# Three-kind attention trunk: gated heads, output projection, residual and layer norm

A Trainium2 kernel in Tile, and a series of changes to it. Each change is traced through the code, then its result is given.

The kernel projects 512 tokens into sixteen heads (stick-breaking, differential and forgetting), gates the attended heads, applies the output projection and finishes with a scaled residual and layer norm. Operands are split into high and low float32r parts so that three TensorE matmuls stand for one float32 product, and all but the first two weight units use a seven-product block scheme over pairs of heads. `tick()` advances a unit clock, and `at_unit` hooks the loading, scoring, transposing and evacuation steps between the projection matmuls, which `pin` keeps in program order. SBUF is shared by tags: `raw`, `t4`, `t2` and `t1` carry weights, the `kx` slots carry activations, and `wk` gives seven scratch slots of 2 KiB. Dependencies on tiles and the release of slots order the engines, and the pool `at` closes before `fin` opens for the layer norm.

## The inputs

The reference program's inputs, by name, type and shape:

~~~text
x: float32 [1, 512, 2048]
w_in: float32 [1, 2048, 8198]
b_f: float32 [1, 6]
diff_lambda: float32 [1, 4, 64]
diff_subln_g: float32 [1, 128]
w_out: float32 [1, 2048, 2048]
ln_g: float32 [1, 2048]
ln_b: float32 [1, 2048]
~~~

## The kernel

This version passes the check below.

~~~python
import math
from contextlib import ExitStack
import concourse.bass as bass
import concourse.tile as tile
from concourse import mybir
from concourse._compat import with_exitstack
from concourse.masks import make_identity
F32 = mybir.dt.float32
F32R = mybir.dt.float32r
AF = mybir.ActivationFunctionType
ALU = mybir.AluOpType
AX = mybir.AxisListType
P = 128
S = 512
D = 2048
NT = S // P
NK = D // P
KC = 2
HD = 128
NF, NS, ND = 6, 6, 4
FW, SW, DW = NF * HD, NS * HD, ND * HD
O_FQ, O_FK, O_FV, O_FG = 0, FW, 2 * FW, 3 * FW
O_SQ = 4 * FW
O_SK, O_SV, O_SG = O_SQ + SW, O_SQ + 2 * SW, O_SQ + 3 * SW
O_DQ = O_SQ + 4 * SW
O_DK, O_DV, O_DG = O_DQ + DW, O_DQ + 2 * DW, O_DQ + 3 * DW
O_FF = O_DQ + 4 * DW
BIG = 1.0e30
ALPHA = 2.0 ** 0.25
LAM_INIT = 0.8 - 0.6 * math.exp(-0.3 * 0)
LN_EPS = 1e-5
SUB_EPS = 1e-5
PSUM = bass.MemoryType.PSUM
ORDER = list(range(NF, NF + NS + ND)) + list(range(NF))
def head_cols(h):
    if h < NF:
        base, w, j = 0, FW, h
    elif h < NF + NS:
        base, w, j = O_SQ, SW, h - NF
    else:
        base, w, j = O_DQ, DW, h - NF - NS
    return tuple(base + i * w + j * HD for i in range(4))
def runs(cols):
    out = []
    for i, c in enumerate(cols):
        if out and out[-1][1] + out[-1][2] == c:
            out[-1][2] += HD
        else:
            out.append([i * HD, c, HD])
    return out
NRES = 3
AHEAD = 2
T0 = 32
TU = 16
PAIRS = [(ORDER[2 * p], ORDER[2 * p + 1]) for p in range(NK // 2)]
SEVEN = (1, 6, 5, 7, 2, 4, 3)
BANK = {1: ("a", 0), 6: ("a", 1), 5: ("b", 0), 7: ("b", 1), 2: ("c", 0), 4: ("c", 1), 3: ("d", 0)}
H2 = S // 2
SECOND = [60] * 7 + [55]
@with_exitstack
def trunk(ctx, tc, x, xt, w_first, w_in, w_ff, b_f, lam_p, subln_g, w_out, ln_g, ln_b, out):
    nc = tc.nc
    V, A, G, T = nc.vector, nc.scalar, nc.gpsimd, nc.tensor
    xf = x[0]
    of = out[0]
    const = ctx.enter_context(tc.tile_pool(name="const", bufs=1))
    wpool = ctx.enter_context(tc.tile_pool(name="wpool", bufs=2))
    kx = ctx.enter_context(tc.tile_pool(name="kx", bufs=1))
    dram = ctx.enter_context(tc.tile_pool(name="dram", bufs=1, space=bass.MemoryType.DRAM))
    ps_p = ctx.enter_context(tc.tile_pool(name="ps_p", bufs=1, space=PSUM))
    ps_a = ctx.enter_context(tc.tile_pool(name="ps_a", bufs=1, space=PSUM))
    def psL(name):
        return ps_a.tile([P, 512], F32, tag="L", bufs=2, name=name)
    def psT(name):
        return ps_a.tile([P, 512], F32, tag="T", bufs=1, name=name)
    def psO(name):
        return ps_a.tile([P, 512], F32, tag="O", bufs=1, name=name)
    pin = tc.keep_in_program_order
    def mm(ps, lhs, rhs, start, stop):
        pin(T.matmul(ps, lhs, rhs, start=start, stop=stop))
    def transpose(dst, src, idt):
        pin(T.transpose(dst, src, idt))
    def mm3(ps, ah, al, bh, bl, first, last, part=None):
        if part in (None, 0):
            mm(ps, ah, bh, first, False)
        if part in (None, 1):
            mm(ps, ah, bl, False, False)
        if part in (None, 2):
            mm(ps, al, bh, False, last)
    def low(lo, src, hi):
        V.tensor_tensor(out=lo, in0=src, in1=hi.bitcast(F32), op=ALU.subtract)
    def split(hi, lo, src, scale=None):
        if scale is None:
            A.copy(hi, src)
            low(lo, src, hi)
        else:
            A.activation(hi, src, AF.Copy, scale=scale)
            V.scalar_tensor_tensor(out=lo, in0=src, scalar=scale, in1=hi.bitcast(F32),
                                   op0=ALU.mult, op1=ALU.subtract)
    NJ = NK // KC
    NU = 4 * len(PAIRS)
    chunks = [("f", 0, j) for j in range(NJ)]
    chunks += [("u", u, j) for u in range(2, NU) for j in range(NK // 4)]
    N_OUT = len(chunks)
    chunks += [("o", g, j) for g in range(4) for j in range(NJ)]
    ready = {}
    RES = N_OUT + 3 * NJ + NRES
    def raw_tile(name, shape):
        return wpool.tile(shape, F32, tag="raw", bufs=3, name=name)
    def part_tiles(name, shape, tag="t4"):
        return tuple(wpool.tile(shape, F32R, tag=f"{tag}{s}", bufs=2, name=f"w{s}{name}") for s in "hl")
    def load_chunk(n):
        kind, g, j = chunks[n]
        if kind == "u":
            raw = raw_tile(f"raw{n}", [P, 4, 256])
            nc.sync.dma_start(raw, w_in[g - 2, j])
            ready[n] = seven(n, raw)
            return
        raw = raw_tile(f"raw{n}", [P, KC, 512])
        if kind == "f":
            nc.sync.dma_start(raw, w_first[j])
        else:
            nc.sync.dma_start(raw, w_out[g, j])
        if n >= RES or n % 3 == 2:
            ready[n] = []
            for k in range(KC):
                if n < RES:
                    hi, lo = part_tiles(f"{n}_{k}", [P, 512], "t2")
                elif slots_left:
                    hi, lo = kx_pair(slots_left.pop(0), [P, 512], f"w{n}_{k}")
                else:
                    hi, lo = [fin.tile([P, 512], F32R, name=f"w{n}_{k}{s}") for s in "hl"]
                ready[n].append((hi, lo))
                pin(A.copy(hi, raw[:, k]))
                pin(V.tensor_tensor(out=lo, in0=raw[:, k], in1=hi.bitcast(F32), op=ALU.subtract))
        else:
            parts = part_tiles(n, [P, KC, 512])
            split(*parts, raw)
            ready[n] = [tuple(t[:, k] for t in parts) for k in range(KC)]
    def seven(n, raw):
        fa = part_tiles(f"a{n}", [P, 4, P], "t2")
        split(*fa, raw[:, :, :P])
        fd = part_tiles(f"d{n}", [P, 2, P], "t1")
        split(*fd, raw[:, 2:4, P:])
        V.tensor_tensor(out=raw[:, 0:2].rearrange("p k (b c) -> p k b c", b=2),
                        in0=raw[:, :, P:].rearrange("p (b k) c -> p k b c", b=2),
                        in1=raw[:, 0:2].rearrange("p k (b c) -> p k b c", b=2), op=ALU.subtract)
        V.tensor_tensor(out=raw[:, 2:4, P:], in0=raw[:, 2:4, P:], in1=raw[:, 0:2, :P], op=ALU.subtract)
        V.tensor_tensor(out=raw[:, 2:4, :P], in0=raw[:, 2:4, :P], in1=raw[:, 2:4, P:], op=ALU.subtract)
        ft = part_tiles(f"t{n}", [P, 4, 256])
        split(*ft, raw)
        return {1: [f[:, 0:2] for f in fa], 2: [f[:, 2:4] for f in fa], 3: fd,
                5: [f[:, 0:2, :P] for f in ft], 7: [f[:, 0:2, P:] for f in ft],
                6: [f[:, 2:4, P:] for f in ft], 4: [f[:, 2:4, :P] for f in ft]}
    def load_late(dst, src):
        pin(nc.sync.dma_start(dst, src))
    events = {}
    clock = [0]
    def at_unit(u, fn):
        events.setdefault(u, []).append(fn)
    def tick():
        for fn in events.pop(clock[0], ()):
            fn()
        clock[0] += 1
    def load_ahead(n):
        if n + AHEAD < len(chunks) and n + AHEAD not in ready:
            load_chunk(n + AHEAD)
    ident = const.tile([P, P], F32, name="ident")
    make_identity(nc, ident)
    ones32 = const.tile([P, P], F32, name="ones32")
    V.memset(ones32, 1.0)
    warm = psO("warm")
    def warm_up(n):
        for _ in range(n):
            mm(warm[:, :P], ones32, ones32, True, True)
    warm_up(5)
    onesr = const.tile([P, P], F32R, name="onesr")
    V.tensor_copy(onesr, ones32)
    xh, xl = {}, {}
    xa, xb, xs = {}, {}, {}
    slots = []
    def x_slot(name):
        tags = (f"h{len(slots)}", f"l{len(slots)}")
        slots.append(tags)
        return tags
    def kx_pair(tags, shape, name):
        return tuple(kx.tile(shape, F32R, tag=t, name=f"{name}{s}") for t, s in zip(tags, "hl"))
    for j in range(NK // 4):
        xa[j] = kx_pair(x_slot(j), [P, 2, H2], f"xa{j}")
        for kt in (4 * j + 2, 4 * j + 3):
            xh[kt], xl[kt] = kx_pair(x_slot(j), [P, S], f"x{kt}")
        xs[j] = [kx_pair(x_slot(j), [P, 2, H2], f"xs{j}_{s}") for s in range(4)]
    def x_parts(kt):
        j, i = divmod(kt, 4)
        if kt in xh:
            return [(slice(0, S), xh[kt], xl[kt])]
        return [(slice(0, H2), xa[j][0][:, i], xa[j][1][:, i]),
                (slice(H2, S), xb[j][0][:, i], xb[j][1][:, i])]
    slots_left = slots[NK:]
    mh, ml = {}, {}
    mixd = dram.tile([NK, P, S], F32, name="mixd")
    cd = dram.tile([NF, S], F32, name="cd")
    qkd = dram.tile([2 * len(PAIRS), P, S], F32, name="qkd")
    with ExitStack() as actx:
        at = actx.enter_context(tc.tile_pool(name="at", bufs=1))
        def wk(name, dt=F32):
            return at.tile([P, S], dt, tag="wk", bufs=7, name=name)
        def st(name):
            return at.tile([P, 1], F32, tag="st", bufs=24, name=name)
        xraw = {}
        for j in range(NK // 4):
            tags = (("g0", "g1"), ("mx", "cb"), ("vh0", "vl0"), ("vh1", "vl1"))[j]
            xb[j] = tuple(at.tile([P, 2, H2], F32R, tag=tag, name=f"xb{j}{s}") for s, tag in zip("hl", tags))
        def load_x(n):
            xraw[n] = at.tile([P, 2, S], F32, tag=("ptl", "pth")[n % 2], bufs=1, name=f"xr{n}")
            if n > 0:
                nc.sync.dma_start(xraw[n], xt[n])
        def split_x(n, ks=(0, 1)):
            j, i = divmod(n, 2)
            for k in ks:
                for cs, hi, lo in x_parts(4 * j + 2 * k + i):
                    split(hi, lo, xraw[n][:, k, cs])
        def x_sums(n):
            j, i = divmod(n, 2)
            r = xraw.pop(n)
            a11, a21, a12, a22 = r[:, 0, :H2], r[:, 0, H2:], r[:, 1, :H2], r[:, 1, H2:]
            s = raw_tile(f"s{n}", [P, 4, H2])
            G.tensor_tensor(out=s[:, 0], in0=a21, in1=a22, op=ALU.add)
            G.tensor_tensor(out=s[:, 1], in0=a11, in1=a21, op=ALU.subtract)
            G.tensor_tensor(out=s[:, 2], in0=s[:, 0], in1=a11, op=ALU.subtract)
            G.tensor_tensor(out=s[:, 3], in0=a12, in1=s[:, 2], op=ALU.subtract)
            for m in range(4):
                split(xs[j][m][0][:, i], xs[j][m][1][:, i], s[:, m])
        lam = const.tile([P, 1], F32, name="lam")
        g8 = const.tile([P, 1], F32, name="g8")
        def constants():
            lp = wk("lp")[:, :256].rearrange("p (a b) -> p a b", a=4)
            load_late(lp, lam_p[0].rearrange("a b -> (a b)").partition_broadcast(P))
            lpp = wk("lpp")[:, :128].rearrange("p (a b) -> p a b", a=2)
            V.tensor_mul(lpp, lp[:, 0::2, :], lp[:, 1::2, :])
            ls = const.tile([P, 2], F32, name="ls")
            V.tensor_reduce(out=ls, in_=lpp, op=ALU.add, axis=AX.X)
            le = const.tile([P, 2], F32, name="le")
            A.activation(le, ls, AF.Exp)
            V.tensor_sub(lam, le[:, 0:1], le[:, 1:2])
            V.tensor_scalar_add(lam, lam, LAM_INIT)
            load_late(g8, subln_g.rearrange("a d -> d a"))
            V.tensor_scalar_mul(g8, g8, 1.0 - LAM_INIT)
        ncq = const.tile([P, NT, NF], F32, name="ncq")
        ff = {}
        def ff_start():
            wf = wk("wf")[:, :NK * NF].rearrange("p (a b) -> p a b", a=NK)
            load_late(wf, w_ff)
            bfc = at.tile([NF, 1], F32, name="bfc")
            load_late(bfc, b_f.rearrange("a h -> h a"))
            wfs = at.tile([P, NK, 32 + NF], F32R, tag="e", bufs=1, name="wfs")
            wz = at.tile([P, NK // 2, 32 + NF], F32, tag="wk", bufs=7, name="wz")
            V.memset(wz, 0.0)
            for i in range(2):
                V.tensor_copy(wfs[:, i * NK // 2:(i + 1) * NK // 2], wz)
            split(wfs[:, :, :NF], wfs[:, :, 32:], wf)
            ff.update(w=wfs, b=bfc)
        def ff_products(k0):
            wfs = ff["w"]
            if k0 == 0:
                ff["ps"] = psO("ffps")
            ps = ff["ps"]
            for kt in ff["order"][k0:k0 + 4]:
                for cs, hi, lo in x_parts(kt):
                    first = kt == ff["order"][0]
                    if first:
                        mm(ps[:32 + NF, cs], wfs[:, kt, :], hi, True, False)
                    mm(ps[:NF, cs], wfs[:, kt, :NF], lo, False, False)
                    if not first:
                        mm(ps[:32 + NF, cs], wfs[:, kt, :], hi, False,
                           kt == ff["order"][-1] and cs.stop == S)
            if k0 + 4 < NK:
                return
            u = wk("ffu")[:NF]
            A.activation(u, ps[:NF], AF.Identity, bias=ff["b"])
            V.tensor_tensor(out=u, in0=u, in1=ps[32:32 + NF], op=ALU.add)
            e = wk("ffe")[:NF]
            A.activation(e, u, AF.Abs)
            A.activation(e, e, AF.Exp, scale=-1.0)
            A.activation(e, e, AF.Ln, bias=1.0)
            V.scalar_tensor_tensor(out=e, in0=u, scalar=0.0, in1=e, op0=ALU.min, op1=ALU.subtract)
            c = wk("ffc")[:NF]
            V.tensor_tensor_scan(out=c, data0=e, data1=e, initial=0.0, op0=ALU.add, op1=ALU.min)
            nc.sync.dma_start(cd, c)
            ff["c"] = c
        ff["order"] = [kt for kt in range(NK) if kt in xh] + [kt for kt in range(NK) if kt not in xh]
        def ff_end():
            c = ff["c"]
            pc = psT("cqps")
            for i in range(NT):
                transpose(pc[:, i * NF:(i + 1) * NF], c[:, i * P:(i + 1) * P], ident[:NF, :NF])
            A.activation(ncq.rearrange("p i h -> p (i h)"), pc[:, :NT * NF], AF.Copy, scale=-1.0)
        qs, ks, vt, mixed = {}, {}, {}, {}
        def evac_qk(h, is_q, src):
            fox, sb = h < NF, NF <= h < NF + NS
            scale = HD ** -0.5 if sb else (-(HD ** -0.5) if fox else -((HD // 2) ** -0.5))
            if not (fox or sb):
                evac_diff(h, is_q, src, scale)
                return
            d, nm = (qs, "q") if is_q else (ks, "k")
            hi = at.tile([P, S], F32R, tag=f"{nm}h", name=f"{nm}h{h}")
            lo = at.tile([P, S], F32R, tag=f"{nm}l", name=f"{nm}l{h}")
            split(hi, lo, src, scale if is_q else None)
            d[h] = (hi, lo)
        def evac_diff(h, is_q, ps, scale):
            top, bot = slice(0, 64), slice(64, P)
            if is_q:
                a = at.tile([P, S], F32R, tag="qh", name=f"qa{h}")
                b = at.tile([P, S], F32R, tag="ql", name=f"qb{h}")
                for tl, hr, lr in ((a, top, bot), (b, bot, top)):
                    A.activation(tl[hr], ps[hr], AF.Copy, scale=scale)
                    V.scalar_tensor_tensor(out=tl[lr], in0=ps[hr], scalar=scale,
                                           in1=tl[hr].bitcast(F32), op0=ALU.mult, op1=ALU.subtract)
                qs[h] = (a, b)
            else:
                a = at.tile([P, S], F32R, tag="kh", name=f"ka{h}")
                b = at.tile([P, S], F32R, tag="kx", name=f"kb{h}")
                lo = at.tile([P, S], F32R, tag="kl", name=f"kl{h}")
                for tl, hr, lr in ((a, top, bot), (b, bot, top)):
                    A.copy(tl[hr], ps[hr])
                    V.tensor_tensor(out=lo[hr], in0=ps[hr], in1=tl[hr].bitcast(F32), op=ALU.subtract)
                for tl, hr, lr in ((a, top, bot), (b, bot, top)):
                    V.tensor_copy(tl[lr], tl[hr].bitcast(F32))
                ks[h] = (a, b, lo)
        def evac_later(p, is_q, src):
            i, u = 0 if is_q else 1, 64 * p + SECOND[p] - (4 if is_q else 3)
            nc.gpsimd.dma_start(qkd[2 * p + i], src)
            back = {}
            def load():
                back[0] = wk(f"{'qk'[i]}c{p}")
                nc.gpsimd.dma_start(back[0], qkd[2 * p + i])
            at_unit(u - 5, load)
            at_unit(u, lambda: evac_qk(PAIRS[p][1], is_q, back[0]))
        def evac_v(h, s, c):
            pt = psL(f"vp{h}")
            for kb in range(NT):
                transpose(pt[:, kb * P:(kb + 1) * P], c[:, kb * P:(kb + 1) * P], ident)
            hi = at.tile([P, NT, HD], F32R, tag=f"vh{s}", name=f"vh{h}")
            lo = at.tile([P, NT, HD], F32R, tag=f"vl{s}", name=f"vl{h}")
            split(hi, lo, pt.rearrange("p (kb d) -> p kb d", d=HD))
            vt[h] = (hi, lo)
        def silu(h, c):
            e = wk(f"ge{h}")
            A.activation(e, c, AF.Abs)
            A.activation(e, e, AF.Exp, scale=-1.0)
            A.activation(e, e, AF.Ln, bias=1.0)
            V.scalar_tensor_tensor(out=e, in0=c, scalar=0.0, in1=e, op0=ALU.min, op1=ALU.subtract)
            A.activation(e, e, AF.Exp)
            G.tensor_tensor(out=c, in0=c, in1=e, op=ALU.mult)
            gt[h] = c
            if h in mixed:
                gate(h)
        gt = {}
        def gate(h):
            mx = mixed[h]
            kt = ORDER.index(h)
            if kt < NK - 2:
                G.tensor_tensor(out=mx, in0=mx, in1=gt[h], op=ALU.mult)
                nc.sync.dma_start(mixd[kt], mx)
            else:
                V.tensor_mul(mx, mx, gt[h])
                into_slot(kt, mx)
        def into_slot(kt, src):
            mh[kt], ml[kt] = kx_pair(slots[kt], [P, S], f"m{kt}")
            split(mh[kt], ml[kt], src)
        def load_mix(kt):
            mr = wk(f"mr{kt}")
            nc.scalar.dma_start(mr, mixd[kt])
            into_slot(kt, mr)
        pt_of, o_of = {}, {}
        def qk_block(ps, h, i):
            n = (i + 1) * P
            bs = slice(i * P, (i + 1) * P)
            (qh, ql), (kh, kl) = qs[h], ks[h]
            mm3(ps[:, :n], qh[:, bs], ql[:, bs], kh[:, :n], kl[:, :n], True, True)
        def qk_diff(ps, h, i):
            n = (i + 1) * P
            bs = slice(i * P, (i + 1) * P)
            for c in range(2):
                mm(ps[c][:, :n], qs[h][c][:, bs], ks[h][c][:, :n], True, False)
            for c in range(2):
                rows = slice(64 * c, 64 * c + 64)
                mm(ps[c][:, :n], qs[h][c][rows, bs], ks[h][2][rows, :n], False, True)
        def softmax_exp(ps, dt_, i, nm):
            n = (i + 1) * P
            u = wk(f"u{nm}")
            m = st(f"m{nm}")
            V.tensor_tensor_reduce(out=u[:, :n], in0=ps[:, :n], in1=dt_, op0=ALU.add, op1=ALU.min,
                                   scale=1.0, scalar=3.0e38, accum_out=m)
            sm = st(f"s{nm}")
            A.activation(u[:, :n], u[:, :n], AF.Exp, bias=m, scale=-1.0, accum_out=sm)
            r = st(f"r{nm}")
            V.reciprocal(r, sm)
            return u, r
        def fox_weights(h, i, aux):
            n = (i + 1) * P
            nm = f"{h}_{i}"
            if i == 0:
                aux["cb"] = at.tile([P, S], F32, tag="cb", bufs=1, name=f"cb{h}")
                nc.gpsimd.dma_start(aux["cb"], cd[h].partition_broadcast(P))
            dt_ = wk(f"d{nm}")
            A.activation(dt_[:, :n], aux["cb"][:, :n], AF.Identity, bias=ncq[:, i, h:h + 1])
            G.affine_select(out=dt_[:, i * P:n], in_=dt_[:, i * P:n], pattern=[[-1, P]], base=0,
                            channel_multiplier=1, compare_op=ALU.is_ge, fill=BIG)
            ps = psL(f"l{nm}")
            qk_block(ps, h, i)
            p, r = softmax_exp(ps, dt_[:, :n], i, nm)
            A.mul(p[:, :n], p[:, :n], r)
            return p
        def sb_weights(h, i, aux):
            n = (i + 1) * P
            nm = f"{h}_{i}"
            ps = psL(f"l{nm}")
            qk_block(ps, h, i)
            z = ps[:, :n]
            e = wk(f"e{nm}")
            ev = e[:, :n]
            A.activation(ev, z, AF.Abs)
            A.activation(ev, ev, AF.Exp, scale=-1.0)
            A.activation(ev, ev, AF.Ln, bias=1.0)
            V.scalar_tensor_tensor(out=ev, in0=z, scalar=0.0, in1=ev, op0=ALU.max, op1=ALU.add)
            G.affine_select(out=e[:, i * P:n], in_=e[:, i * P:n], pattern=[[-1, P]], base=-1,
                            channel_multiplier=1, compare_op=ALU.is_ge, fill=0.0)
            rv = wk(f"rs{nm}")
            V.tensor_tensor_scan(out=rv[:, :n][:, ::-1], data0=ev[:, ::-1], data1=ev[:, ::-1],
                                 initial=0.0, op0=ALU.add, op1=ALU.max)
            V.tensor_tensor(out=rv[:, :n], in0=z, in1=rv[:, :n], op=ALU.subtract)
            G.affine_select(out=rv[:, i * P:n], in_=rv[:, i * P:n], pattern=[[-1, P]], base=-1,
                            channel_multiplier=1, compare_op=ALU.is_ge, fill=-BIG)
            A.activation(rv[:, :n], rv[:, :n], AF.Exp)
            return rv
        def diff_weights(h, i, aux):
            n = (i + 1) * P
            if i == 0:
                slope = 2.0 ** (-8.0 * (h - NF - NS + 1) / ND)
                eb = aux["eb"] = at.tile([P, S], F32, tag="cb", bufs=1, name=f"eb{h}")
                G.iota(eb, pattern=[[-1, S]], base=S - P, channel_multiplier=1,
                       allow_small_or_imprecise_dtypes=True)
                A.activation(eb, eb, AF.Copy, scale=slope)
                G.affine_select(out=eb[:, S - P:], in_=eb[:, S - P:], pattern=[[-1, P]], base=0,
                                channel_multiplier=1, compare_op=ALU.is_ge, fill=BIG)
            ps = [psL(f"l{h}_{i}_{c}") for c in range(2)]
            qk_diff(ps, h, i)
            pr = [softmax_exp(ps[c], aux["eb"][:, S - n:], i, f"{h}_{i}_{c}") for c in range(2)]
            (p0, r0), (p1, r1) = pr
            V.tensor_mul(r1, r1, lam)
            A.mul(p1[:, :n], p1[:, :n], r1)
            V.scalar_tensor_tensor(out=p0[:, :n], in0=p0[:, :n], scalar=r0, in1=p1[:, :n],
                                   op0=ALU.mult, op1=ALU.subtract)
            return p0
        def transpose_w(h, i, w):
            if i % 2 == 0:
                pt_of[h] = (at.tile([P, NT, H2], F32R, tag="pth", bufs=1, name=f"pth{h}_{i}"),
                            at.tile([P, NT, H2], F32R, tag="ptl", bufs=1, name=f"ptl{h}_{i}"))
            pth, ptl = pt_of[h]
            pt = psT(f"pt{h}_{i}")
            for kb in range(i + 1):
                transpose(pt[:, kb * P:(kb + 1) * P], w[:, kb * P:(kb + 1) * P], ident)
            src = pt[:, :(i + 1) * P].rearrange("p (kb q) -> p kb q", q=P)
            q = slice(i % 2 * P, (i % 2 + 1) * P)
            split(pth[:, :i + 1, q], ptl[:, :i + 1, q], src)
        def weighted_v(h, half):
            if half == 0:
                o_of[h] = psO(f"o{h}")
            o = o_of[h]
            pth, ptl = pt_of[h]
            vh, vl = vt[h]
            n = 2 * half + 2
            for kb in range(n):
                q0 = P if kb == n - 1 else 0
                mm3(o[:, half * H2 + q0:(half + 1) * H2], vh[:, kb], vl[:, kb],
                    pth[:, kb, q0:], ptl[:, kb, q0:], half == 0 and kb == 0, half == 1 and kb == n - 1)
        def head_out(h, aux):
            o = o_of[h]
            mx = at.tile([P, S], F32, tag="mx", name=f"mx{h}")
            A.copy(mx, o)
            if not NF + NS <= h:
                mixed[h] = mx
                if h in gt:
                    gate(h)
                return
            sq = wk(f"sq{h}")
            A.activation(sq, o, AF.Square)
            sqh, sql = wk(f"sqh{h}", F32R), wk(f"sql{h}", F32R)
            split(sqh, sql, sq)
            aux.update(mx=mx, sq=(sqh, sql))
        def sub_norm(h, aux):
            ss = psO(f"ss{h}")
            mm(ss, onesr, aux["sq"][0], True, False)
            mm(ss, onesr, aux["sq"][1], False, True)
            v = wk(f"v{h}")
            V.tensor_scalar(out=v, in0=ss, scalar1=1.0 / HD, scalar2=SUB_EPS, op0=ALU.mult, op1=ALU.add)
            y, t = wk(f"ry{h}"), wk(f"rt{h}")
            rsqrt(v, y, t)
            mx = aux["mx"]
            V.scalar_tensor_tensor(out=mx, in0=mx, scalar=g8, in1=y, op0=ALU.mult, op1=ALU.mult)
            mixed[h] = mx
            if h in gt:
                gate(h)
        def rsqrt(v, y, t):
            A.activation(y, v, AF.Ln)
            A.activation(y, y, AF.Exp, scale=-0.5)
            V.tensor_mul(t, y, y)
            V.scalar_tensor_tensor(out=t, in0=t, scalar=-0.5, in1=v, op0=ALU.mult, op1=ALU.mult)
            V.scalar_tensor_tensor(out=y, in0=t, scalar=1.5, in1=y, op0=ALU.add, op1=ALU.mult)
        def attend(h, u0, every, lag, rest):
            weights = fox_weights if h < NF else sb_weights if h < NF + NS else diff_weights
            aux, ws = {}, {}
            def scores(i):
                ws[i] = weights(h, i, aux)
            for i in range(NT):
                at_unit(u0 + i * every, lambda i=i: scores(i))
                at_unit(u0 + i * every + lag, lambda i=i: transpose_w(h, i, ws.pop(i)))
                if i % 2 == 1:
                    u = u0 + i * every + lag + rest
                    at_unit(u, lambda i=i: weighted_v(h, i // 2))
            at_unit(u, lambda: head_out(h, aux))
            if h >= NF + NS:
                at_unit(u + 7, lambda: sub_norm(h, aux))
        for p, (ha, hb) in enumerate(PAIRS):
            every, lag = (6, 10 if NF + NS <= ha else 8) if p < len(PAIRS) - 1 else (5, 8)
            attend(ha, 64 * p + 34, every, lag, 5)
            attend(hb, 64 * p + SECOND[p], every, lag, 5)
        load_x(0)
        first = raw_tile("raw0", [P, KC, 512])
        ready[0] = [part_tiles(f"0_{k}", [P, 512], "t2") for k in range(KC)]
        for k in range(KC):
            nc.sync.dma_start(xraw[0][:, k], xt[0, :, k])
            nc.scalar.dma_start(first[:, k], w_first[0, :, k])
        A.preload_act_table_set("natural_log_exp_and_others")
        for k in range(KC):
            split_x(0, (k,))
            hi, lo = ready[0][k]
            V.tensor_copy(hi, first[:, k])
            V.tensor_tensor(out=lo, in0=first[:, k], in1=hi.bitcast(F32), op=ALU.subtract)
        warm_up(5)
        load_x(1)
        load_chunk(1)
        load_x(2)
        split_x(1)
        for n in range(3, NJ):
            at_unit(4 * n - 8, lambda n=n: load_x(n))
        for n in range(2, NJ):
            at_unit(4 * n - 6, lambda n=n: split_x(n))
        for n in range(NJ):
            at_unit(max(1, 4 * n - 1), lambda n=n: x_sums(n))
        at_unit(40, constants)
        at_unit(24, ff_start)
        for k0 in range(0, NK, 4):
            at_unit(T0 + 1 + k0 // 2, lambda k0=k0: ff_products(k0))
        at_unit(T0 + 20, ff_end)
        def bank(u, b):
            return ps_p.tile([P, 512], F32, tag=f"pj{b}", name=f"p{u}{b}")
        acc = [bank(0, b) for b in "abcd"]
        def product(n, k, c, part=None):
            kt = n // 2 * 4 + n % 2 + 2 * k
            hi, lo = ready[n][k]
            ps = slice(c * P, (c + 1) * P)
            for cs, bh, bl in x_parts(kt):
                mm3(acc[c][:, cs], hi[:, ps], lo[:, ps], bh, bl, kt == 0 and cs.start == 0,
                    kt == NK - 1 and cs.stop == S, part)
        for n in range(NJ):
            if n == 0:
                load_chunk(AHEAD)
                for k in range(KC):
                    for part in range(3):
                        for c in range(4):
                            if k == KC - 1 and part == 2:
                                tick()
                            product(n, k, c, part)
            for c in range(4) if n > 0 else ():
                if c == 0:
                    load_ahead(n)
                tick()
                for k in range(KC):
                    product(n, k, c)
                if n == NJ - 1:
                    if c % 2 == 0:
                        evac_qk(PAIRS[0][0], c < 2, acc[c])
                    else:
                        cc = wk(f"{'q' if c < 2 else 'k'}r")
                        A.copy(cc, acc[c])
                        evac_later(0, c < 2, cc)
            del ready[n]
        part = {}
        def combine(u, pr, pb):
            pair, kind = PAIRS[u // 4], u % 4
            if pr == 6:
                e = part["e"] = at.tile([P, 3, H2], F32, tag="e", name=f"e{u}")
                A.copy(e[:, 0:3:2], pb["a"].rearrange("p (b t) -> p b t", b=2))
                V.tensor_tensor(out=e[:, 2], in0=e[:, 0], in1=e[:, 2], op=ALU.add)
                return
            if pr not in (7, 4, 3):
                return
            e = part["e"]
            if pr == 7:
                for c in range(2):
                    part[c] = (at.tile([P, S], F32, tag=f"g{c}", name=f"g{pair[c]}") if kind == 3
                               else wk(f"c{u}_{c}"))
                V.tensor_tensor(out=e[:, 1:3], in0=e[:, 2:3].to_broadcast([P, 2, H2]),
                                in1=pb["b"].rearrange("p (b t) -> p b t", b=2), op=ALU.add)
                V.tensor_tensor(out=part[1][:, H2:], in0=e[:, 1], in1=pb["b"][:, H2:], op=ALU.add)
                return
            if pr == 4:
                c = 0
                V.tensor_tensor(out=part[0].rearrange("p (b t) -> p b t", b=2), in0=e[:, 0:3:2],
                                in1=pb["c"].rearrange("p (b t) -> p b t", b=2), op=ALU.add)
            else:
                c = 1
                V.tensor_tensor(out=part[1][:, :H2], in0=e[:, 1], in1=pb["d"][:, :H2], op=ALU.add)
            h, cc = pair[c], part[c]
            if kind < 2 and c == 0:
                evac_qk(h, kind == 0, cc)
            elif kind < 2:
                evac_later(u // 4, kind == 0, cc)
            elif kind == 2:
                at_unit(clock[0] + 2 + c, lambda h=h, c=c, cc=cc: evac_v(h, c, cc))
            else:
                at_unit(clock[0] + 2 + 3 * c, lambda h=h, cc=cc: silu(h, cc))
        n = NJ
        for u in range(2, NU):
            pb = {}
            for j in range(NK // 4):
                load_ahead(n)
                wp = ready[n]
                xp = {1: xa[j], 5: xs[j][0], 7: xs[j][1], 6: xs[j][2], 3: xs[j][3]}
                for m, pr in enumerate(SEVEN):
                    if m % 2 == 0:
                        tick()
                    b, half = BANK[pr]
                    if b not in pb:
                        pb[b] = bank(u, b)
                    dst = pb[b][:, half * H2:(half + 1) * H2]
                    for i in range(2):
                        if pr in xp:
                            bh, bl = xp[pr][0][:, i], xp[pr][1][:, i]
                        else:
                            kt, cs = 4 * j + 2 + i, slice(0, H2) if pr == 2 else slice(H2, S)
                            bh, bl = xh[kt][:, cs], xl[kt][:, cs]
                        mm3(dst, wp[pr][0][:, i], wp[pr][1][:, i], bh, bl,
                            j == 0 and i == 0 and half == 0,
                            j == NK // 4 - 1 and i == 1 and (half == 1 or pr == 3))
                    if j == NK // 4 - 1:
                        combine(u, pr, pb)
                del ready[n]
                n += 1
                if u == NU - 1 and j < 2:
                    for kt in range(7 * j, 7 * j + 7):
                        load_mix(kt)
        def out_product(n, k, kt, t, c0, ps):
            ts = slice(t * P, (t + 1) * P)
            cs = slice(c0, c0 + ps.shape[-1])
            hi, lo = ready[n][k]
            mm3(ps, mh[kt][:, ts], ml[kt][:, ts], hi[:, cs], lo[:, cs], kt == 0, kt == NK - 1)
        def out_chunk(g, j, acc, last):
            n = N_OUT + g * NJ + j
            load_ahead(n)
            for t in range(NT):
                tick()
                for k in range(KC):
                    out_product(n, k, j * KC + k, t, 0, acc[t])
                if last is not None and j == NJ - 1:
                    last(t)
            del ready[n]
        acc0 = [bank("o0", b) for b in "abcd"]
        for j in range(NJ):
            out_chunk(0, j, acc0, None)
        for u in sorted(events):
            for fn in events.pop(u):
                fn()
    fin = ctx.enter_context(tc.tile_pool(name="fin", bufs=1))
    yt = []
    for t in range(NT):
        y = fin.tile([P, D], F32, name=f"y{t}")
        pin(nc.scalar.dma_start(y[:, :512], xf[t * P:(t + 1) * P, :512]))
        yt.append(y)
    for t in range(NT):
        pin(nc.scalar.dma_start(yt[t][:, 512:], xf[t * P:(t + 1) * P, 512:]))
    gb = fin.tile([P, D], F32, name="gb")
    pin(nc.scalar.dma_start(gb, ln_g[0].partition_broadcast(P)))
    epsc = fin.tile([P, 1], F32, name="epsc")
    V.memset(epsc, LN_EPS)
    bb = fin.tile([P, D], F32, name="bb")
    pin(nc.scalar.dma_start(bb, ln_b[0].partition_broadcast(P)))
    stt = [fin.tile([P, 8, 6], F32, name=f"stt{t}") for t in range(NT)]
    def y_evac(t, c, ps):
        n = ps.shape[-1]
        ysl = yt[t][:, c * 256:c * 256 + n]
        V.scalar_tensor_tensor(out=ysl, in0=ysl, scalar=ALPHA, in1=ps, op0=ALU.mult, op1=ALU.add)
        for i in range(n // 256):
            V.bn_stats(out=stt[t][:, c + i, :], in_=ysl[:, i * 256:(i + 1) * 256])
    def layer_norm(t):
        y = yt[t]
        mv = fin.tile([P, 2], F32, name=f"mv{t}")
        V.bn_aggr(out=mv, in_=stt[t])
        v = fin.tile([P, 1], F32, name=f"lv{t}")
        V.tensor_scalar_add(v, mv[:, 1:2], LN_EPS)
        r = fin.tile([P, 1], F32, name=f"lr{t}")
        tt = fin.tile([P, 1], F32, name=f"lt{t}")
        nm_ = fin.tile([P, 1], F32, name=f"ln{t}")
        cut = (0, 512, 1024, 1280, 1536, 1792, D) if t == NT - 1 else (0, 512, 1024, 1536, D)
        on_v = 4 if t == NT - 1 else 2
        cols = [slice(c0, c1) for c0, c1 in zip(cut, cut[1:])]
        def centre(cs):
            pin(V.scalar_tensor_tensor(out=y[:, cs], in0=y[:, cs], scalar=mv[:, 0:1], in1=gb[:, cs],
                                       op0=ALU.subtract, op1=ALU.mult))
        A.activation(r, mv[:, 1:2], AF.Ln, bias=epsc)
        A.activation(r, r, AF.Exp, scale=-0.5)
        centre(cols[0])
        pin(V.scalar_tensor_tensor(out=tt, in0=r, scalar=r, in1=v, op0=ALU.mult, op1=ALU.mult))
        pin(V.scalar_tensor_tensor(out=r, in0=tt, scalar=-3.0, in1=r, op0=ALU.add, op1=ALU.mult))
        pin(V.scalar_tensor_tensor(out=nm_, in0=mv[:, 0:1], scalar=-1.0, in1=r,
                                   op0=ALU.mult, op1=ALU.mult))
        for cs in cols[on_v:]:
            A.activation(y[:, cs], y[:, cs], AF.Identity, bias=nm_, scale=r)
            G.tensor_tensor(out=y[:, cs], in0=y[:, cs], in1=gb[:, cs], op=ALU.mult)
            G.tensor_tensor(out=y[:, cs], in0=y[:, cs], in1=bb[:, cs], op=ALU.add)
        for cs in cols[:on_v]:
            if cs.start:
                centre(cs)
            V.scalar_tensor_tensor(out=y[:, cs], in0=y[:, cs], scalar=r, in1=bb[:, cs],
                                   op0=ALU.mult, op1=ALU.add)
        for cs in cols:
            nc.sync.dma_start(of[t * P:(t + 1) * P, cs], y[:, cs])
    def spare(g):
        return [psL(f"o{g}_0"), psL(f"o{g}_1"), psT(f"o{g}_2"), psO(f"o{g}_3")]
    for t in range(NT):
        y_evac(t, 0, acc0[t])
    for g in (1, 2):
        acc = spare(g) if g == 1 else [bank(f"o{g}", b) for b in "abcd"]
        for j in range(NJ):
            out_chunk(g, j, acc, lambda t: y_evac(t, 2 * g, acc[t]))
    pin(V.tensor_scalar_mul(gb, gb, -0.5))
    g = 3
    acc = [[(0, a)] for a in spare(g)]
    acc[-1] = [(0, acc[-1][0][1][:, :256]), (256, bank("end", "a")[:, :256])]
    for j in range(NRES):
        n = N_OUT + g * NJ + j
        for i in (n + AHEAD, n + AHEAD + j + 1):
            if i < len(chunks) and i not in ready:
                load_chunk(i)
        for t in range(NT):
            for c0, ps in acc[t]:
                for k in range(KC):
                    out_product(n, k, j * KC + k, t, c0, ps)
    for n in range(RES, len(chunks)):
        if n not in ready:
            load_chunk(n)
    for t in range(NT):
        for c0, ps in acc[t]:
            for j in range(NRES, NJ):
                for k in range(KC):
                    out_product(N_OUT + g * NJ + j, k, j * KC + k, t, c0, ps)
            y_evac(t, 6 + c0 // 256, ps)
        layer_norm(t)
_INS = ["x", "x_t", "w_first", "w_in", "w_ff", "b_f", "diff_lambda", "diff_subln_g", "w_out", "ln_g", "ln_b"]
_OUTS = [((1, S, D), "float32")]
def _layout(inputs):
    import numpy as _np
    a = {k: _np.asarray(v) for k, v in inputs.items()}
    w1 = a["w_in"][0].reshape(NK // 4, 4, P, -1)
    units = [head_cols(h)[i] for h, _ in PAIRS for i in range(4)]
    w2 = a["w_out"][0].reshape(NK, P, D)[ORDER].reshape(NK // KC, KC, P, 4, 512)
    return dict(
        a,
        x_t=a["x"][0].T.reshape(NK // 4, 2, 2, P, S).transpose(0, 2, 3, 1, 4).reshape(NK // 2, P, 2, S),
        w_first=_np.concatenate([w1[..., c:c + 256] for c in units[:2]], -1).reshape(
            NK // 4, 2, 2, P, 512).transpose(0, 2, 3, 1, 4).reshape(NK // 2, P, 2, 512),
        w_in=_np.stack([w1[..., c:c + 256].transpose(0, 2, 1, 3) for c in units[2:]]),
        w_ff=w1[..., O_FF:O_FF + NF].transpose(2, 0, 1, 3).reshape(P, NK, NF),
        w_out=w2.transpose(3, 0, 2, 1, 4),
    )
def kernel(**inputs):
    import numpy as _np
    import concourse.bacc as _bacc
    import concourse.tile as _tile
    from concourse import mybir as _mybir
    from concourse.bass_utils import run_bass_kernel_spmd as _run
    nc = _bacc.Bacc("TRN2", target_bir_lowering=False, num_devices=1)
    inputs = _layout(inputs)
    arrays, args = {}, []
    for name in _INS:
        a = _np.ascontiguousarray(inputs[name])
        arrays[f"in_{name}_dram"] = a
        args.append(nc.dram_tensor(f"in_{name}_dram", a.shape, _mybir.dt.from_np(a.dtype), kind="ExternalInput").ap())
    for i, (shape, dtype) in enumerate(_OUTS):
        dt = _mybir.dt.from_np(_np.dtype(dtype))
        args.append(nc.dram_tensor(f"out_{i}_dram", shape, dt, kind="ExternalOutput").ap())
    with _tile.TileContext(nc, schedule_with_timeline_sim=True) as tc:
        trunk(tc, *args)
    r = _run(nc, [arrays], core_ids=[0])
    return r.results[0]["out_0_dram"]
~~~

## The check

Each version is built for the chip and then run in the instruction-level simulator with its race detector on. The run must end, and the outputs must be finite and agree with the reference within bounds. A version can fail by a data race (a PSUM bank conflict among them), a semaphore race, a deadlock, NaN or inf, wrong values, a read of memory that it has not written, or a refusal by the build. The simulator fills memory that was never written with NaN and refuses most reads of bytes that still belong to an earlier tile. Tile gives a tile its slot at its first write; tiles of one tag take their slots in the order in which the code first writes them, while other ready work may be reordered; a deadlock over slots is found when the kernel is built.

## Change 1, to the kernel above

~~~diff
--- before.py
+++ after.py
@@ -234,9 +234,9 @@
         lam = const.tile([P, 1], F32, name="lam")
         g8 = const.tile([P, 1], F32, name="g8")
         def constants():
-            lp = wk("lp")[:, :256].rearrange("p (a b) -> p a b", a=4)
+            lp = const.tile([P, 4, 64], F32, name="lp")
             load_late(lp, lam_p[0].rearrange("a b -> (a b)").partition_broadcast(P))
-            lpp = wk("lpp")[:, :128].rearrange("p (a b) -> p a b", a=2)
+            lpp = const.tile([P, 2, 64], F32, name="lpp")
             V.tensor_mul(lpp, lp[:, 0::2, :], lp[:, 1::2, :])
             ls = const.tile([P, 2], F32, name="ls")
             V.tensor_reduce(out=ls, in_=lpp, op=ALU.add, axis=AX.X)
@@ -249,11 +249,11 @@
         ncq = const.tile([P, NT, NF], F32, name="ncq")
         ff = {}
         def ff_start():
-            wf = wk("wf")[:, :NK * NF].rearrange("p (a b) -> p a b", a=NK)
+            wf = at.tile([P, NK, NF], F32, name="wf")
             load_late(wf, w_ff)
             bfc = at.tile([NF, 1], F32, name="bfc")
             load_late(bfc, b_f.rearrange("a h -> h a"))
-            wfs = at.tile([P, NK, 32 + NF], F32R, tag="e", bufs=1, name="wfs")
+            wfs = at.tile([P, NK, 32 + NF], F32R, tag="pth", bufs=1, name="wfs")
             wz = at.tile([P, NK // 2, 32 + NF], F32, tag="wk", bufs=7, name="wz")
             V.memset(wz, 0.0)
             for i in range(2):
~~~

The change gives `lp` and `lpp` their own `const` tiles and `wf` its own `at` tile, and moves `wfs` from tag `e` to the single-buffer tag `pth`. Two things are to be checked: whether `wfs` can get the `pth` slot between the last read of `xraw[7]` in `x_sums` and the first `pth` write in `transpose_w`, and whether the added tiles fit in SBUF.

`load_x(7)` fills `xraw[7]` in `pth` at unit 20 and `split_x(7)` reads it at 22. `ff_start` is at 24 and `x_sums(7)` at 27. So the first write of `wfs`, an unpinned `V.tensor_copy` from `wz`, waits for four `G.tensor_tensor` reads written after it.

Those reads need `xraw[7]` and a `raw` slot for `s`. `raw` slots are freed by splits, whose targets are fresh `xs` tiles or are freed by pinned matmuls; the first matmul on `wfs` is at `T0 + 1` = 33, so none before unit 27 needs `wfs`. `ff_products` last reads `wfs` at 39, and `transpose_w(6, 0)` first writes `pth` at 34 + 8 = 42. There is no circle.

`wfs` has 16 × 38 × 4 = 2,432 bytes, inside the 4,096 of `pth`; `e` keeps 3,072 for `combine`. `lp`, `lpp` and `wf` add 1,024, 512 and 384. `const` is 3,296, `wpool` 40,960, `kx` 114,688 and `at` 53,408: 212,352 bytes. The Trainium skill's SBUF page leaves 224 − 16, about 208 KiB, so the tiles fit. `fin`, which opens after `at` closes, needs less than `at`, 50,592 bytes.

Verdict: it passes the check.

Result: the version passed the check.

## Change 2, to the kernel above

~~~diff
--- before.py
+++ after.py
@@ -249,7 +249,7 @@
         ncq = const.tile([P, NT, NF], F32, name="ncq")
         ff = {}
         def ff_start():
-            wf = wk("wf")[:, :NK * NF].rearrange("p (a b) -> p a b", a=NK)
+            wf = at.tile([P, NK, NF], F32, name="wf")
             load_late(wf, w_ff)
             bfc = at.tile([NF, 1], F32, name="bfc")
             load_late(bfc, b_f.rearrange("a h -> h a"))
@@ -327,15 +327,10 @@
                 for tl, hr, lr in ((a, top, bot), (b, bot, top)):
                     V.tensor_copy(tl[lr], tl[hr].bitcast(F32))
                 ks[h] = (a, b, lo)
+        def qk_tile(is_q, h):
+            return at.tile([P, S], F32, tag="qc" if is_q else "kc", name=f"{'q' if is_q else 'k'}c{h}")
         def evac_later(p, is_q, src):
-            i, u = 0 if is_q else 1, 64 * p + SECOND[p] - (4 if is_q else 3)
-            nc.gpsimd.dma_start(qkd[2 * p + i], src)
-            back = {}
-            def load():
-                back[0] = wk(f"{'qk'[i]}c{p}")
-                nc.gpsimd.dma_start(back[0], qkd[2 * p + i])
-            at_unit(u - 5, load)
-            at_unit(u, lambda: evac_qk(PAIRS[p][1], is_q, back[0]))
+            at_unit(64 * p + SECOND[p] - (4 if is_q else 3), lambda: evac_qk(PAIRS[p][1], is_q, src))
         def evac_v(h, s, c):
             pt = psL(f"vp{h}")
             for kb in range(NT):
~~~

The change removes the round trip through `qkd`, so `evac_later` keeps `src` on chip until the delayed `evac_qk`, and gives `wf` its own tile. Two things are to be checked: whether the seven `wk` slots serve every tile first written while the waiting `src` tiles are held, and whether each deferred lambda reads the complete projection of its own `PAIRS[p][1]`.

For pair 0, `qr` is written at unit 29 and read at 56, `kr` at 31 and 57. At unit 46 `wk` also holds `ffc` (39 to 52), the weights of `scores(1)` (40 to 48) and `c2_1`, five in all; `e` and `rv` make seven. `e` ends, then `c2_0` makes seven again. At unit 40, `lp` and `lpp` join `qr`, `kr`, `ffc` and two weight tiles: seven. In the last pair, unit 448 + 49 holds two waiting tiles, one weight tile, two value tiles, `dt_` and `u`: seven. Differential pairs reach six. Since first writes keep code order, the earliest pending instruction always finds a slot. `wf` adds 384 bytes, for 205.9 of 208 KiB; `qk_tile` is never called.

The lambda captures `p`, `is_q` and `src`, parameters of one `evac_later` call. `combine` calls it at `pr` 3, after `part[1][:, H2:]` (`pr` 7) and `part[1][:, :H2]`, head `pair[1]`. Pair 0 copies `acc[1]` and `acc[3]` whole. The evacuation follows the first head's `scores(3)` and precedes its own first scores.

Verdict: it passes the check.

Result: the version passed the check.

## Change 3, on top of change 2

~~~diff
--- before.py
+++ after.py
@@ -249,7 +249,7 @@
         ncq = const.tile([P, NT, NF], F32, name="ncq")
         ff = {}
         def ff_start():
-            wf = at.tile([P, NK, NF], F32, name="wf")
+            wf = wk("wf")[:, :NK * NF].rearrange("p (a b) -> p a b", a=NK)
             load_late(wf, w_ff)
             bfc = at.tile([NF, 1], F32, name="bfc")
             load_late(bfc, b_f.rearrange("a h -> h a"))
@@ -472,7 +472,7 @@
                     pth[:, kb, q0:], ptl[:, kb, q0:], half == 0 and kb == 0, half == 1 and kb == n - 1)
         def head_out(h, aux):
             o = o_of[h]
-            mx = at.tile([P, S], F32, tag="mx", name=f"mx{h}")
+            mx = at.tile([P, S], F32, tag="mx", bufs=2, name=f"mx{h}")
             A.copy(mx, o)
             if not NF + NS <= h:
                 mixed[h] = mx
~~~

The change puts `wf` back in a `wk` slot and requests `bufs=2` for the `mx` tile in `head_out`. Two things are to be checked: whether `wf` finds a place among the seven `wk` slots without blocking the `src` tiles held for `evac_qk`, and whether tag `mx`, which `xb[1]` requests with the pool's default `bufs`, admits two buffers within SBUF.

`ff_start` runs at unit 24, and `wf` and `wz` are the only `wk` tiles then: `qr` is first written at unit 29 and `kr` at 31. The last reader of `wf` is `split(wfs[:, :, :NF], wfs[:, :, 32:], wf)` in the same function, so two of seven slots are used and returned. The held `src` tiles are not blocked.

The `xb` loop gives `xb[1]` the tags `("mx", "cb")`, through `at.tile([P, 2, H2], F32R, tag=tag, ...)` with no `bufs`. The pool is opened with `bufs=1`, so `mx` is recorded with one slot before any unit runs. `head_out` first runs for head 6 at 34 + 18 + 8 + 5 = unit 65, inside `tick()`, and asks for the same tag with `bufs=2`.

A tag is one set of slots shared by all its tiles, so it cannot have both counts. The second 2 KiB slot would fit, at 207.5 of 208 KiB; bytes do not decide. No access on a chip is at fault, but the contradictory request stops the build before `A.copy(mx, o)` is traced.

Verdict: the build refuses it.

Result: the version was refused by the build.

~~~text
AssertionError: In a pool, same tags must have the same bufs, align_bytes and offset, but bufs 2 != 1 or align_bytes 32 != 32 or offset None != None for mx
  line 629, in trunk: tick()
  line 163, in tick: fn()
  line 517, in <lambda>: at_unit(u, lambda: head_out(h, aux))
  line 475, in head_out: mx = at.tile([P, S], F32, tag="mx", bufs=2, name=f"mx{h}")
~~~

## Change 4, to the kernel above

~~~diff
--- before.py
+++ after.py
@@ -224,7 +224,7 @@
             j, i = divmod(n, 2)
             r = xraw.pop(n)
             a11, a21, a12, a22 = r[:, 0, :H2], r[:, 0, H2:], r[:, 1, :H2], r[:, 1, H2:]
-            s = raw_tile(f"s{n}", [P, 4, H2])
+            s = wpool.tile([P, 4, H2], F32, tag="tl", bufs=2, name=f"s{n}")
             G.tensor_tensor(out=s[:, 0], in0=a21, in1=a22, op=ALU.add)
             G.tensor_tensor(out=s[:, 1], in0=a11, in1=a21, op=ALU.subtract)
             G.tensor_tensor(out=s[:, 2], in0=s[:, 0], in1=a11, op=ALU.subtract)
@@ -234,9 +234,9 @@
         lam = const.tile([P, 1], F32, name="lam")
         g8 = const.tile([P, 1], F32, name="g8")
         def constants():
-            lp = wk("lp")[:, :256].rearrange("p (a b) -> p a b", a=4)
+            lp = const.tile([P, 4, 64], F32, name="lp")
             load_late(lp, lam_p[0].rearrange("a b -> (a b)").partition_broadcast(P))
-            lpp = wk("lpp")[:, :128].rearrange("p (a b) -> p a b", a=2)
+            lpp = const.tile([P, 2, 64], F32, name="lpp")
             V.tensor_mul(lpp, lp[:, 0::2, :], lp[:, 1::2, :])
             ls = const.tile([P, 2], F32, name="ls")
             V.tensor_reduce(out=ls, in_=lpp, op=ALU.add, axis=AX.X)
~~~

The change moves the `s` tile of `x_sums` from the `raw` tag to a `wpool` tag `tl` with two buffers, and gives `lp` and `lpp` their own `const` tiles. Two things are to be checked: whether all pools together still fit in a partition of SBUF, and whether two `tl` slots let each `s` be written and split in order beside the `raw` loads.

`s` is 4 × 256 × 4 = 4,096 bytes, so two `tl` slots add 8,192 to `wpool`. `raw` keeps its three slots for `load_chunk`, and `wpool` becomes 12,288 + 16,384 + 8,192 + 4,096 + 8,192 = 49,152. `lp` and `lpp` raise `const` from 1,760 to 3,296. The 28 pairs of `kx` take 114,688. These three pools stay open and total 167,136 bytes.

`at` needs 14,336 for `wk`, 16,384 for the eight `xb` tags, 10,240 for `qh`, `ql`, `kh`, `kl` and `kx`, 8,192 for `pth` and `ptl`, 3,072 for `e`, 768 for `st` and 32 for `bfc`: 53,024. Taking `lp` and `lpp` out of `wk` does not shrink it. The sum is 220,160, and the Trainium skill's SBUF page leaves about 208 KiB. `at` does not fit. `fin`, whose `y`, `gb` and `bb` tiles alone take 49,152, would not fit either, but `at` is opened first.

The `tl` order is sound, since each `s` is written and split within one `x_sums` call, but the pools exceed the partition.

Verdict: the build refuses it.

Result: the version was refused by the build.

~~~text
ValueError: Not enough space for pool "at" with 51.78125 kb per partition, max_allocated=0 in MemoryType.SB. There was 44.625 kb per partition left
  Pool allocated at kernel.py:205
  line 795, in kernel: trunk(tc, *args)
~~~

## Change 5, to the kernel above

~~~diff
--- before.py
+++ after.py
@@ -112,9 +112,9 @@
     def load_chunk(n):
         kind, g, j = chunks[n]
         if kind == "u":
-            raw = raw_tile(f"raw{n}", [P, 4, 256])
+            raw = raw_tile(f"raw{n}", [P, 4, 2, P])
             nc.sync.dma_start(raw, w_in[g - 2, j])
-            ready[n] = seven(n, raw)
+            ready[n] = seven(n, raw, w_in[g - 2, j])
             return
         raw = raw_tile(f"raw{n}", [P, KC, 512])
         if kind == "f":
@@ -137,21 +137,20 @@
             parts = part_tiles(n, [P, KC, 512])
             split(*parts, raw)
             ready[n] = [tuple(t[:, k] for t in parts) for k in range(KC)]
-    def seven(n, raw):
-        fa = part_tiles(f"a{n}", [P, 4, P], "t2")
-        split(*fa, raw[:, :, :P])
-        fd = part_tiles(f"d{n}", [P, 2, P], "t1")
-        split(*fd, raw[:, 2:4, P:])
-        V.tensor_tensor(out=raw[:, 0:2].rearrange("p k (b c) -> p k b c", b=2),
-                        in0=raw[:, :, P:].rearrange("p (b k) c -> p k b c", b=2),
-                        in1=raw[:, 0:2].rearrange("p k (b c) -> p k b c", b=2), op=ALU.subtract)
-        V.tensor_tensor(out=raw[:, 2:4, P:], in0=raw[:, 2:4, P:], in1=raw[:, 0:2, :P], op=ALU.subtract)
-        V.tensor_tensor(out=raw[:, 2:4, :P], in0=raw[:, 2:4, :P], in1=raw[:, 2:4, P:], op=ALU.subtract)
-        ft = part_tiles(f"t{n}", [P, 4, 256])
+    def seven(n, raw, src):
+        b11 = wpool.tile([P, 2, P], F32, tag="b11", bufs=2, name=f"b11_{n}")
+        nc.sync.dma_start(b11, src[:, 0])
+        nc.gpsimd.dma_start(raw[:, 0:2], src[:, 1:3], accum_op=ALU.add)
+        f1 = part_tiles(f"a{n}", [P, 2, P], "t1")
+        split(*f1, b11)
+        f2 = part_tiles(f"b{n}", [P, 2, 2, P], "t2")
+        split(*f2, raw[:, 2:4])
+        V.tensor_tensor(out=raw[:, 2], in0=raw[:, 2], in1=raw[:, 0], op=ALU.add)
+        V.tensor_tensor(out=raw[:, 3], in0=raw[:, 3], in1=raw[:, 2], op=ALU.add)
+        ft = part_tiles(f"t{n}", [P, 4, 2, P])
         split(*ft, raw)
-        return {1: [f[:, 0:2] for f in fa], 2: [f[:, 2:4] for f in fa], 3: fd,
-                5: [f[:, 0:2, :P] for f in ft], 7: [f[:, 0:2, P:] for f in ft],
-                6: [f[:, 2:4, P:] for f in ft], 4: [f[:, 2:4, :P] for f in ft]}
+        factor = {1: (f1, None), 3: (f2, 0), 2: (f2, 1), 5: (ft, 0), 7: (ft, 1), 6: (ft, 2), 4: (ft, 3)}
+        return {m: f if b is None else [s[:, b] for s in f] for m, (f, b) in factor.items()}
     def load_late(dst, src):
         pin(nc.sync.dma_start(dst, src))
     events = {}
@@ -225,10 +224,10 @@
             r = xraw.pop(n)
             a11, a21, a12, a22 = r[:, 0, :H2], r[:, 0, H2:], r[:, 1, :H2], r[:, 1, H2:]
             s = raw_tile(f"s{n}", [P, 4, H2])
-            G.tensor_tensor(out=s[:, 0], in0=a21, in1=a22, op=ALU.add)
-            G.tensor_tensor(out=s[:, 1], in0=a11, in1=a21, op=ALU.subtract)
+            G.tensor_tensor(out=s[:, 0], in0=a21, in1=a22, op=ALU.subtract)
+            G.tensor_tensor(out=s[:, 1], in0=a21, in1=a11, op=ALU.subtract)
             G.tensor_tensor(out=s[:, 2], in0=s[:, 0], in1=a11, op=ALU.subtract)
-            G.tensor_tensor(out=s[:, 3], in0=a12, in1=s[:, 2], op=ALU.subtract)
+            G.tensor_tensor(out=s[:, 3], in0=a12, in1=s[:, 2], op=ALU.add)
             for m in range(4):
                 split(xs[j][m][0][:, i], xs[j][m][1][:, i], s[:, m])
         lam = const.tile([P, 1], F32, name="lam")
@@ -603,8 +602,8 @@
                     part[c] = (at.tile([P, S], F32, tag=f"g{c}", name=f"g{pair[c]}") if kind == 3
                                else wk(f"c{u}_{c}"))
                 V.tensor_tensor(out=e[:, 1:3], in0=e[:, 2:3].to_broadcast([P, 2, H2]),
-                                in1=pb["b"].rearrange("p (b t) -> p b t", b=2), op=ALU.add)
-                V.tensor_tensor(out=part[1][:, H2:], in0=e[:, 1], in1=pb["b"][:, H2:], op=ALU.add)
+                                in1=pb["b"].rearrange("p (b t) -> p b t", b=2), op=ALU.subtract)
+                V.tensor_tensor(out=part[1][:, H2:], in0=pb["b"][:, H2:], in1=e[:, 1], op=ALU.subtract)
                 return
             if pr == 4:
                 c = 0
@@ -612,7 +611,7 @@
                                 in1=pb["c"].rearrange("p (b t) -> p b t", b=2), op=ALU.add)
             else:
                 c = 1
-                V.tensor_tensor(out=part[1][:, :H2], in0=e[:, 1], in1=pb["d"][:, :H2], op=ALU.add)
+                V.tensor_tensor(out=part[1][:, :H2], in0=pb["d"][:, :H2], in1=e[:, 1], op=ALU.subtract)
             h, cc = pair[c], part[c]
             if kind < 2 and c == 0:
                 evac_qk(h, kind == 0, cc)
@@ -771,7 +770,8 @@
         x_t=a["x"][0].T.reshape(NK // 4, 2, 2, P, S).transpose(0, 2, 3, 1, 4).reshape(NK // 2, P, 2, S),
         w_first=_np.concatenate([w1[..., c:c + 256] for c in units[:2]], -1).reshape(
             NK // 4, 2, 2, P, 512).transpose(0, 2, 3, 1, 4).reshape(NK // 2, P, 2, 512),
-        w_in=_np.stack([w1[..., c:c + 256].transpose(0, 2, 1, 3) for c in units[2:]]),
+        w_in=_np.stack([w1[..., c:c + 256].reshape(NK // 4, 2, 2, P, 2, P).transpose(0, 3, 1, 4, 2, 5).reshape(
+            NK // 4, P, 4, 2, P)[:, :, [0, 1, 3, 2]] for c in units[2:]]),
         w_ff=w1[..., O_FF:O_FF + NF].transpose(2, 0, 1, 3).reshape(P, NK, NF),
         w_out=w2.transpose(3, 0, 2, 1, 4),
     )
~~~

The change reorders `w_in`, forms two weight sums in `seven` with an accumulating DMA, loads `b11` separately, and alters signs in `x_sums` and `combine`. Two things are to be checked: whether the accumulation into `raw[:, 0:2]` is ordered after the load of `raw` and before its readers, and whether the seven products with the new signs still combine to the same projections.

`nc.sync.dma_start(raw, w_in[g - 2, j])` writes all four blocks, and the GpSimd DMA with `accum_op=ALU.add` rewrites `raw[:, 0:2]`. The Trainium skill's DMA page puts accumulation on GpSimd and orders dependent DMAs only by the completion semaphore. Both name the same bytes of one tile, so the tracked dependency makes GpSimd wait for the load. `V.tensor_tensor` on `raw[:, 2]` and `split(*ft, raw)` read the sums and wait for the accumulation; `split(*f2, raw[:, 2:4])` reads other bytes, before the in-place adds. `b11` adds 2,048 bytes, for 212,480 of about 212,800.

The layout gives B11, B12, B22, B21. The factors become T5 = B11+B12, T7 = B12+B22, T6 = T5+B22, T4 = T6+B21. The activations are S5 = a21−a22, S7 = a21−a11, S6 = S5−a11, S3 = a12+S6. This is the old scheme with a12, a22, B12 and B21 negated: products 3, 5 and 7 change sign, and so does head 1's output; in product 4 both T4 and a22 change sign, so it keeps its own. `combine` subtracts 5 and 7 from P1+P6, adds 4, and forms P7 − `e[:, 1]` and P3 − `e[:, 1]`, which restores both heads' projections.

Verdict: it passes the check.

Result: the version passed the check.
